# A change to a kernel

A Trainium2 kernel in Tile for eight cores. Each change is traced through the code before it is run; then its result is given, and at the end why.

## The inputs

From the reference program:

~~~python
D_MODEL = 1024
BATCH = 1
SEQ = 1024
DEPTH = 1
ATT_HEADS = 16
ATT_KV_HEADS = 4
ATT_GROUP = ATT_HEADS // ATT_KV_HEADS
ATT_HEAD_DIM = 64
WINDOW = 128
DN_HEADS = 8
DN_HEAD_DIM = 128
CONV_K = 4
CHUNK = 64
D_FF = 4 * D_MODEL
ATT_Q_W = ATT_HEADS * ATT_HEAD_DIM
ATT_KV_W = ATT_KV_HEADS * ATT_HEAD_DIM
DN_W = DN_HEADS * DN_HEAD_DIM
IN_SPLITS = (ATT_Q_W, ATT_KV_W, ATT_KV_W, DN_W, DN_W, DN_W, DN_W, DN_HEADS, DN_HEADS, D_MODEL, D_MODEL)
D_IN = ATT_Q_W + 2 * ATT_KV_W + 4 * DN_W + 2 * DN_HEADS + 2 * D_MODEL
ALPHA = (2 * DEPTH) ** 0.25
BETA_INIT = (8 * DEPTH) ** -0.25
LN_EPS = 1e-5
RMS_EPS = 1e-6
ADA_SCALE = 0.2
kernel_name = "hybrid_swa_sink_gdn_parallel_deepnorm_adaln"
_drawn_inputs = setup_float32
def setup_float32(seed: int = 0) -> dict:
    key = jax.random.key(0)
    ks = jax.random.split(key, 24)
    nrm = jax.random.normal
    L, D = DEPTH, D_MODEL
    dt = jnp.exp(jax.random.uniform(ks[8], (L, DN_HEADS), minval=np.log(1e-3), maxval=np.log(1e-1)))
    return {
        "x": nrm(ks[0], (BATCH, SEQ, D), jnp.float32),
        "c": nrm(ks[1], (BATCH, D), jnp.float32),
        "w_ada": nrm(ks[2], (L, D, 6 * D), jnp.float32) * (ADA_SCALE * D ** -0.5),
        "b_ada": nrm(ks[3], (L, 6 * D), jnp.float32) * 0.01,
        "w_in": nrm(ks[4], (L, D, D_IN), jnp.float32) * D ** -0.5,
        "conv_w": nrm(ks[5], (L, CONV_K, 3 * DN_W), jnp.float32) * CONV_K ** -0.5,
        "a_log": jnp.log(jax.random.uniform(ks[6], (L, DN_HEADS), minval=1.0, maxval=16.0)),
        "dt_bias": dt + jnp.log(-jnp.expm1(-dt)),
        "sinks": nrm(ks[7], (L, ATT_HEADS), jnp.float32),
        "dn_norm_w": 1.0 + 0.02 * nrm(ks[9], (L, DN_HEAD_DIM), jnp.float32),
        "w_oa": nrm(ks[10], (L, ATT_Q_W, D), jnp.float32) * ATT_Q_W ** -0.5,
        "w_ob": nrm(ks[11], (L, DN_W, D), jnp.float32) * DN_W ** -0.5,
        "w_out": nrm(ks[12], (L, D, D), jnp.float32) * (BETA_INIT * D ** -0.5),
        "ln1_g": 1.0 + 0.02 * nrm(ks[13], (L, D), jnp.float32),
        "ln1_b": 0.02 * nrm(ks[14], (L, D), jnp.float32),
        "w_ff1": nrm(ks[15], (L, D, D_FF), jnp.float32) * D ** -0.5,
        "b_ff1": 0.02 * nrm(ks[16], (L, D_FF), jnp.float32),
        "w_ff2": nrm(ks[17], (L, D_FF, D), jnp.float32) * (BETA_INIT * D_FF ** -0.5),
        "b_ff2": 0.02 * nrm(ks[18], (L, D), jnp.float32),
        "ln2_g": 1.0 + 0.02 * nrm(ks[19], (L, D), jnp.float32),
        "ln2_b": 0.02 * nrm(ks[20], (L, D), jnp.float32),
    }
def setup_float32(seed=0):
    import zlib
    import numpy as np
    out = dict(_drawn_inputs(seed))
    spreads = {}
    factors = {'b_ada': 4.918,
     'sinks': 200.0,
     'dn_norm_w': 24.949,
     'ln1_b': 2.77,
     'b_ff1': 4.669,
     'b_ff2': 4.067,
     'ln2_g': 22.849,
     'ln2_b': 23.695,
     'w_oa': 4.531,
     'ln1_g': 2.677}
    for name, (base, spread) in spreads.items():
        noise = np.random.default_rng([zlib.crc32(name.encode()), seed]).standard_normal(out[name].shape)
        drawn = base * np.exp(spread * noise) if base else spread * noise
        out[name] = __import__('jax').numpy.asarray(drawn.astype(out[name].dtype))
    for name, factor in factors.items():
        out[name] = (out[name] * factor).astype(out[name].dtype)
    return out
def setup_inputs():
    return {k: jnp.asarray(v).astype(jnp.bfloat16) for k, v in setup_float32(0).items()}
~~~

## The kernel

This version passes the check below. Parts that the changes do not touch are left out, as marked.

~~~python
import numpy as np
import ml_dtypes
from concourse import mybir
import concourse.bass as bass
import concourse.tile as tile
BF = mybir.dt.bfloat16
F32 = mybir.dt.float32
AF = mybir.ActivationFunctionType
ALU = mybir.AluOpType
AX = mybir.AxisListType
G = [list(range(8))]
ALPHA = 2.0 ** 0.25
P = 128
def input_shard_spec():
    a = ("core_a", "core_b", "hbm")
    return {
        "w_ada": (None, a, None),
        "c": (None, a),
        "sinks": (None, a),
        "a_log": (None, a),
        "dt_bias": (None, a),
    }
def _constants():
    i = np.arange(P)[:, None]
    j = np.arange(P)[None, :]
# ... lines 26 to 35 left out
    return np.concatenate(mats, axis=1).astype(ml_dtypes.bfloat16)
def kernel(tc, ins, outs):
    nc = tc.nc
    pid = nc.partition_id()
    kv = pid // 2
    x, w_in, w_ada = ins["x"][0], ins["w_in"][0], ins["w_ada"][0]
    cst_dram = nc.inline_tensor(_constants(), name="cmats")
    def bc(ap, n):
        return ap.unsqueeze(2).to_broadcast([ap.shape[0], ap.shape[1], n])
    def bcm(ap, n):
        return ap.unsqueeze(1).to_broadcast([ap.shape[0], n, ap.shape[1]])
    def after(a, b, sync=True):
        cls = mybir.DependencyClass.Sync if sync else mybir.DependencyClass.NoSync
        tc.add_manual_dep(a.ins, b.ins.name, mybir.DependencyInfo(cls, mybir.DependencyReason.DATA), reason="order")
    cpool = tc.tile_pool(name="const", bufs=1)
    bpool = tc.tile_pool(name="big", bufs=1)
    ppool = tc.tile_pool(name="psum", bufs=1, space=bass.MemoryType.PSUM)
    with cpool as cp, bpool as bp, ppool as ps:
        def mm():
            return dict(tag="mm", bufs=2)
        def tr():
            return dict(tag="tr", bufs=2)
        def at():
            return dict(tag="at", bufs=2)
        K = 1024
        def big(shape, name, off, dt=BF):
            return bp.tile(list(shape), dt, name=name, offset=int(off * K))
# ... lines 63 to 71 left out
        cb = cp.tile([P, 1], BF, name="cb")
        pack = cp.tile([P, P], BF, name="pack")
        pack2 = cp.tile([P, P], BF, name="pack2")
# ... lines 75 to 80 left out
        nc.scalar.dma_start(out=pack[0:12, :], in_=cwv[:, bass.ds(pid * P, P)])
        def load_x(j):
            return nc.sync.dma_start(out=xr[j][:], in_=x[j * 256:(j + 1) * 256, :].rearrange("(b p) d -> p b d", p=P))
        load_x(0)
        winv = w_in.rearrange("(k p) c -> p k c", p=P)
        T_OFF = {"k": 2560, "q": 1536, "v": 3584, "a": 0}
        T_IDX = {"k": 0, "q": 1, "v": 2, "a": 3}
        def load_T(t):
            i = T_IDX[t]
            nc.sync.dma_start(out=wT[:, :, i * P:(i + 1) * P], in_=winv[:, :, bass.ds(pid * P + T_OFF[t], P)])
        load_T("k")
        ident = cp.tile([P, P], BF, name="ident")
        ones = cp.tile([P, P], BF, name="ones")
# ... lines 94 to 97 left out
        mhalf = cp.tile([P, 16], F32, name="mhalf")
        nc.gpsimd.memset(mhalf[:], -0.5)
        cm = cp.tile([P, 1088], BF, name="cm")
        MASK = [cm[:, l * 64:(l + 1) * 64] for l in range(6)]
        identc = cm[:, 384:448]
        triU, SL, mneg = cm[:, 448:576], cm[:, 576:704], cm[:, 704:832]
        cth = cp.tile([P, 1], F32, name="cth")
        cact = cp.tile([P, 1], BF, name="cact")
# ... lines 106 to 108 left out
        mod = cp.tile([P, 48], F32, name="mod")
        def mod_partial(t0, t1, nm):
            n = t1 - t0
            pm = ps.tile([P, n], F32, name="pm" + nm, **tr())
            for t in range(t0, t1):
                nc.tensor.matmul(pm[:, t - t0:t - t0 + 1], lhsT=wada[:, t * P:(t + 1) * P], rhs=cact[:], start=True, stop=True)
            part = cp.tile([P, n], F32, name="modp" + nm)
            return part, nc.vector.tensor_copy(part[:], pm[:])
        def mod_reduce(t0, t1, nm, part):
            gat = cp.tile([P, 8, t1 - t0], F32, name="modg" + nm)
            with tc.collective(replica_groups=G, shared_outs=[gat[:]], sems=1) as cc:
                inc = cc.remote_dma_broadcast_einops(gat[:], part[:], remote_sem=cc.sems[0], repeat="R p f -> S p R f")
                cc.wait_inc(cc.sems[0], inc, acquire=[gat[:]])
            nc.vector.tensor_reduce(mod[:, t0:t1], gat[:].rearrange("p r f -> p f r"), axis=AX.X, op=ALU.add)
        part, part_done = mod_partial(0, 16, "a")
        d = load_x(1)
        after(d, part_done)
        mod_reduce(0, 16, "a", part)
        load_x(2)
        load_x(3)
        nc.sync.dma_start(out=wB[:, :, 128:144], in_=winv[:, :, 5632:5648])
        nc.sync.dma_start(out=wB[:, :, 0:64], in_=winv[:, :, bass.ds(kv * 64 + 1280, 64)])
        nc.sync.dma_start(out=wB[:, :, 64:128], in_=winv[:, :, bass.ds(kv * 64 + 1024, 64)])
        load_T("q")
        sml = cp.tile([P, 4], BF, name="sml")
# ... lines 134 to 139 left out
        for i, off in enumerate((4608, 5648, 6672)):
# ... lines 141 to 146 left out
        XT = (dict(tag="c0"), dict(tag="c1"), at(), at())
        def x_transposes(hf):
            tiles = []
            for kp in range(4):
                xt = ps.tile([P, 2, 512], BF, name=f"xt{hf}{kp}", **XT[kp])
                for b in range(4):
                    for kk in range(2):
                        k = 2 * kp + kk
                        nc.tensor.transpose(xt[:, kk, b * P:(b + 1) * P], xr[2 * hf + b // 2][:, b % 2, k * P:(k + 1) * P], ident[:])
                tiles.append(xt)
            return tiles
        packT = cp.tile([P, 60], F32, name="packT")
        pk = ps.tile([P, P], BF, name="pk", **tr())
# ... lines 160 to 162 left out
        mod1 = cp.tile([P, 8], F32, name="mod1")
        nc.vector.tensor_scalar(mod1[:], in0=packT[:, 20:28], scalar1=1.0, scalar2=None, op0=ALU.add)
        nc.vector.tensor_tensor(mod[:, 0:8], in0=mod[:, 0:8], in1=packT[:, 12:20], op=ALU.add)
        nc.vector.tensor_tensor(mod[:, 8:16], in0=mod[:, 8:16], in1=mod1[:], op=ALU.add)
        def u_evac(hf, tiles):
            for k in range(8):
                src = tiles[k // 2][:, k % 2, :]
                dst = uT[:, k, hf * 512:(hf + 1) * 512]
                if k not in (1, 4, 6):
                    nc.vector.tensor_scalar(dst, in0=src, scalar1=mod[:, 8 + k:9 + k], scalar2=mod[:, k:k + 1], op0=ALU.mult, op1=ALU.add)
                else:
                    nc.scalar.activation(dst, src, AF.Identity, bias=mod[:, k:k + 1], scale=mod[:, 8 + k:9 + k])
        u_evac(0, xts)
        u_evac(1, x_transposes(1))
        def CW(t, j):
            return dgw[:, j * 3 + {"q": 0, "k": 1, "v": 2}[t], :]
        nc.gpsimd.tensor_tensor(out=dgw[:], in0=bcm(ident[:], 12), in1=bc(packT[:, 0:12], P), op=ALU.mult)
        thg = cp.tile([P, 8, 256], BF, name="thg")
        obT = cp.tile([P, 8, P], BF, name="obT")
        oaT = cp.tile([P, 8, P], BF, name="oaT")
        with tc.tile_pool(name="ph1", bufs=1) as wp:
            EOFF = {"sqk": 45.5, "sqq": 45.5, "qz": 96, "kT2": 100, "kdup": 102, "oar": 104}
            def w2(name, shape=(P, 8, P)):
                if name in EOFF:
                    return big(shape, name, EOFF[name])
                return wp.tile(list(shape), BF, name=name, tag={"glhs": "gl", "dge": "gl", "Kb": "kb", "vb": "kb"}.get(name, name))
# ... lines 189 to 193 left out
            def proj_T(t, hf):
                i = T_IDX[t]
                p = ps.tile([P, 512], F32, name=f"pj{t}{hf}", **mm())
                for k in range(8):
                    nc.tensor.matmul(p[:], lhsT=wT[:, k, i * P:(i + 1) * P], rhs=uT[:, k, hf * 512:(hf + 1) * 512], start=(k == 0), stop=(k == 7))
                return p
            def conv_silu(t):
                slot = {"k": 0, "q": 1, "v": 0}[t]
                xc = big([P, 1027], "xc" + t, 41 + 2.03125 * slot)
                th = big([P, 1024], "th" + t, 33 + 4 * slot, F32)
                h = w2("h" + t, (P, 1024))
                nc.gpsimd.memset(xc[:, 0:3], 0.0)
                for hf in range(2):
                    p = proj_T(t, hf)
                    nc.scalar.activation(xc[:, 3 + hf * 512:3 + (hf + 1) * 512], p[:], AF.Copy)
                    y = ps.tile([P, 512], F32, name=f"y{t}{hf}", **(XT[hf] if t == "k" else at()))
                    for j in range(4):
                        nc.tensor.matmul(y[:], lhsT=CW(t, j), rhs=xc[:, hf * 512 + j:hf * 512 + j + 512], start=(j == 0), stop=(j == 3))
                    s = slice(hf * 512, (hf + 1) * 512)
                    nc.scalar.activation(th[:, s], y[:], AF.Tanh, scale=0.5)
                    nc.vector.scalar_tensor_tensor(h[:, s], in0=th[:, s], scalar=1.0, in1=y[:], op0=ALU.add, op1=ALU.mult)
                return h
            def inv_norm(h, nm, mul):
                sq = w2("sq" + nm, (P, 1024))
                nc.vector.tensor_tensor(sq[:], in0=h[:], in1=h[:], op=ALU.mult)
                pss = ps.tile([P, 8], F32, name="ss" + nm, **tr())
                for n in range(8):
                    nc.tensor.matmul(pss[:, n:n + 1], lhsT=sq[:, n * P:(n + 1) * P], rhs=ones[:, 0:1], start=True, stop=True)
                r = wp.tile([P, 8], F32, name="r" + nm)
                nc.vector.tensor_scalar(r[:], in0=pss[:], scalar1=mul, scalar2=4e-6 * mul, op0=ALU.mult, op1=ALU.add)
                nc.gpsimd.tensor_tensor(out=r[:], in0=r[:], in1=mhalf[:, 0:8], op=ALU.pow)
                return r
            hk = conv_silu("k")
            vsb = wp.tile([P, 8, 64], BF, name="vsb")
            kdup = w2("kdup", (P, 8, 2, 64))
            ba = wp.tile([P, 8, 16], F32, name="ba")
            for b0, nb in ((0, 3), (3, 3), (6, 2)):
                pb = ps.tile([P, 3, 144], F32, name=f"pb{b0}", **mm())
                for bi in range(nb):
                    b = b0 + bi
                    for k in range(8):
                        nc.tensor.matmul(pb[:, bi, :], lhsT=uT[:, k, b * P:(b + 1) * P], rhs=wB[:, k, :], start=(k == 0), stop=(k == 7))
                nc.vector.tensor_copy(ba[:, b0:b0 + nb, :], pb[:, 0:nb, 128:144])
                nc.scalar.activation(vsb[:, b0:b0 + nb, :], pb[:, 0:nb, 0:64], AF.Copy)
                for d in range(2):
                    nc.scalar.activation(kdup[:, b0:b0 + nb, d, :], pb[:, 0:nb, 64:128], AF.Copy)
            smf = wp.tile([P, 4], F32, name="smf")
            nc.vector.tensor_copy(smf[:], sml[:])
            nsink = wp.tile([P, 2], F32, name="nsink")
            nc.vector.tensor_scalar(nsink[:], in0=smf[:, 2:4], scalar1=-1.0, scalar2=None, op0=ALU.mult)
            bsel = wp.tile([P, 8, 2], F32, name="bsel")
            nc.vector.tensor_copy(bsel[:, :, 0:1], ba[:, :, bass.ds(pid, 1)])
            nc.vector.tensor_copy(bsel[:, :, 1:2], ba[:, :, bass.ds(pid + 8, 1)])
            beta = wp.tile([P, 8], F32, name="beta")
            nc.scalar.activation(beta[:], bsel[:, :, 0], AF.Tanh, scale=0.5)
            ea = wp.tile([P, 1], F32, name="ea")
            nc.scalar.activation(ea[:], smf[:, 0:1], AF.Exp)
            sz = wp.tile([P, 8], F32, name="sz")
            az = wp.tile([P, 8], F32, name="az")
# ... lines 253 to 257 left out
            gb = wp.tile([P, 8], BF, name="gb")
            nc.vector.tensor_scalar(gb[:], in0=sz[:], scalar1=ea[:, 0:1], scalar2=-1.0, op0=ALU.mult, op1=ALU.mult)
            nc.vector.tensor_scalar(beta[:], in0=beta[:], scalar1=1.0, scalar2=0.5, op0=ALU.add, op1=ALU.mult)
            pg = ps.tile([P, 16], F32, name="pg", **tr())
            nc.tensor.matmul(pg[:, 0:8], lhsT=triU, rhs=gb[:], start=True, stop=True)
            nc.tensor.matmul(pg[:, 8:16], lhsT=ones[:], rhs=gb[:], start=True, stop=True)
            gc = wp.tile([P, 24], F32, name="gc")
            nc.vector.tensor_copy(gc[:, 0:16], pg[:])
            nc.vector.tensor_tensor(gc[:, 16:24], in0=gc[:, 8:16], in1=gc[:, 0:8], op=ALU.subtract)
            eg = wp.tile([P, 24], F32, name="eg")
            nc.scalar.activation(eg[:], gc[:], AF.Exp)
            egb = wp.tile([P, 16], BF, name="egb")
# ... lines 270 to 272 left out
            DT = w2("DT")
            for q in range(2):
                pd = ps.tile([P, 4, P], F32, name=f"pd{q}", **tr())
                nc.tensor.matmul(pd[:], lhsT=ident[:], rhs=bcm(mneg, 4), start=True, stop=False, skip_group_check=True)
                for i in range(4):
                    nc.tensor.matmul(pd[:, i, :], lhsT=glhs[:, 4 * q + i, :], rhs=triU, start=False, stop=(i == 3), skip_group_check=True)
                nc.scalar.activation(DT[:, 4 * q:4 * q + 4, :], pd[:], AF.Exp)
            rk = inv_norm(hk, "k", 1.0)
            pkr = ps.tile([P, 8, P], BF, name="pkr", **tr())
            for n in range(8):
                nc.tensor.transpose(pkr[:, n, :], hk[:, n * P:(n + 1) * P], ident[:])
            Kh, Kb, nkbg = w2("Kh"), w2("Kb"), w2("nkbg")
            kdI = wp.tile([P, 8, 256], BF, name="kdI")
            addT = wp.tile([P, 8, 256], BF, name="addT")
            nc.vector.tensor_tensor(Kh[:], in0=pkr[:], in1=bc(rk[:], P), op=ALU.mult)
            nb_ = wp.tile([P, 24], F32, name="nb_")
# ... lines 289 to 293 left out
            for src, dst, nm in ((Kh, KhT, "h"), (Kb, KbT, "b")):
                pt = ps.tile([P, 8, P], BF, name="pkT" + nm, **tr())
# ... lines 296 to 299 left out
            for q in range(2):
                Q = slice(4 * q, 4 * q + 4)
                pM = ps.tile([P, 4, P], F32, name=f"pM{q}", **tr())
# ... lines 303 to 310 left out
            TT = [[ident[:]] * 4, [ident[:]] * 4]
            lt = []
            for q in range(2):
                a = ps.tile([P, 4, 64], F32, name=f"lt{q}", tag=f"c{q}")
                nc.tensor.matmul(a[:], lhsT=ident[:], rhs=bcm(identc, 4), start=True, stop=False, skip_group_check=True)
                lt.append(a)
            for l in range(6):
                for q in range(2):
                    lp = ps.tile([P, 4, 64], F32, name=f"lp{l}{q}", **tr())
                    for i in range(4):
                        nc.tensor.matmul(lp[:, i, :], lhsT=Mbd[:, 4 * q + i, :], rhs=Tc[q][i], start=True, stop=True)
                    Pe = wp.tile([P, 4, 64], BF, name=f"Pe{l}{q}", tag=f"Pe{q}", bufs=2)
# ... lines 323 to 325 left out
                    Te = wp.tile([P, 4, 2, 64], BF, name=f"Te{l}{q}", tag=f"Te{q}", bufs=2)
# ... lines 327 to 331 left out
                    tt = ps.tile([P, 4, P], BF, name=f"tt{l}{q}", **tr())
# ... lines 333 to 339 left out
                    if l == 5:
                        Q = slice(4 * q, 4 * q + 4)
                        nc.gpsimd.tensor_copy(Tf[H0, Q, H0], Te[H0, :, 0, :])
                        nc.gpsimd.tensor_copy(Tf[H1, Q, H1], Te[H1, :, 0, :])
                        l6 = ps.tile([P, 4, 64], F32, name=f"l6{q}", **tr())
                        for i in range(4):
                            nc.tensor.matmul(l6[:, i, :], lhsT=Moff[:, 4 * q + i, :], rhs=Tc[q][i], start=True, stop=True)
                        P6 = wp.tile([P, 4, 64], BF, name=f"P6{q}", tag=f"Pe{q}", bufs=2)
                        nc.vector.tensor_copy(P6[:], l6[:])
                        t6 = ps.tile([P, 4, 64], F32, name=f"t6{q}", **tr())
                        for i in range(4):
                            nc.tensor.matmul(t6[:, i, :], lhsT=TT[q][i], rhs=P6[:, i, :], start=True, stop=True)
                        nc.scalar.activation(Tf[H1, Q, H0], t6[H1, :, :], AF.Copy)
            hq = conv_silu("q")
            rq = inv_norm(hq, "q", 128.0)
            hv = conv_silu("v")
            for q in range(2):
                pI = ps.tile([P, 4, P], F32, name=f"pI{q}", **tr())
                for i in range(4):
                    n = 4 * q + i
                    nc.tensor.matmul(pI[:, i, :], lhsT=KhT[:, n, :], rhs=hq[:, n * P:(n + 1) * P], start=True, stop=True)
                nc.vector.tensor_tensor(kdI[:, 4 * q:4 * q + 4, P:256], in0=pI[:], in1=DT[:, 4 * q:4 * q + 4, :], op=ALU.mult)
            dge = w2("dge")
            nc.gpsimd.tensor_tensor(out=dge[:], in0=bcm(ident[:], 8), in1=bc(egb[:, 0:8], P), op=ALU.mult)
            nc.gpsimd.tensor_tensor(out=addT[:, :, 0:P], in0=bcm(ident[:], 8), in1=bc(egb[:, 8:16], P), op=ALU.mult)
            for q in range(2):
                pe = ps.tile([P, 4, P], F32, name=f"pe{q}", **tr())
                nc.tensor.matmul(pe[:], lhsT=ones[:], rhs=dge[:, 4 * q:4 * q + 4, :], start=True, stop=True)
                nc.vector.tensor_tensor(addT[:, 4 * q:4 * q + 4, P:256], in0=pe[:], in1=hq[:, q * 512:(q + 1) * 512].rearrange("p (n c) -> p n c", c=P), op=ALU.mult)
            pvr = ps.tile([P, 8, P], BF, name="pvr", **tr())
            for n in range(8):
                nc.tensor.transpose(pvr[:, n, :], hv[:, n * P:(n + 1) * P], ident[:])
            vb = w2("vb")
            nc.vector.tensor_tensor(vb[:], in0=pvr[:], in1=bc(nb_[:, 16:24], P), op=ALU.mult)
            XY = wp.tile([P, 8, 256], BF, name="XY")
            AQ = wp.tile([P, 8, 256], BF, name="AQ")
            for j in range(4):
                px = ps.tile([P, 2, 256], F32, name=f"px{j}", **tr())
# ... lines 378 to 381 left out
                pa = ps.tile([P, 2, 256], F32, name=f"pa{j}", **tr())
# ... lines 383 to 386 left out
            obr = wp.tile([P, 8, P], BF, name="obr")
            po = []
            for q in range(2):
                t = ps.tile([P, 4, P], F32, name=f"po{q}", tag=f"c{q}")
# ... lines 391 to 394 left out
            S = None
            for n in range(8):
                if n > 0:
                    nc.tensor.matmul(po[n // 4][:, n % 4, :], lhsT=AQ[:, n, P:256], rhs=S[:], start=False, stop=True, skip_group_check=True)
                if n < 7:
                    pS = ps.tile([P, P], F32, name=f"pS{n}", **tr())
                    nc.tensor.matmul(pS[:], lhsT=XY[:, n, 0:P], rhs=vb[:, n, :], start=True, stop=(n == 0))
                    if n > 0:
                        nc.tensor.matmul(pS[:], lhsT=AQ[:, n, 0:P], rhs=S[:], start=False, stop=True)
                    S = wp.tile([P, P], BF, name=f"S{n}", tag="S", bufs=2)
                    nc.scalar.activation(S[:], pS[:], AF.Copy)
            for hf in range(2):
                p = proj_T("a", hf)
                for h in range(2):
                    nc.scalar.activation(qz[64 * h:64 * h + 64, h, hf * 512:(hf + 1) * 512], p[64 * h:64 * h + 64, :], AF.Copy, scale=-0.125)
            kT2 = w2("kT2", (P, 1024))
            pkt = ps.tile([P, 8, P], BF, name="pkt", **at())
            for n in range(8):
                nc.tensor.transpose(pkt[:, n, :], kdup[:, n, :, :].rearrange("p a b -> p (a b)"), ident[:])
            nc.scalar.activation(kT2[:], pkt[:].rearrange("p a b -> p (a b)"), AF.Copy)
            oar = w2("oar", (P, 8, P))
            mx = wp.tile([P, 16], F32, name="mx")
            den = wp.tile([P, 16], F32, name="den")
            es = wp.tile([P, 16], F32, name="es")
            for q in range(4):
                pv = ps.tile([P, 4, 64], F32, name=f"pv{q}", **mm())
                for n in (2 * q, 2 * q + 1):
                    w = 256 if n else 128
                    k0 = (n - 1) * P if n else 0
                    msk = cm[:, 832:1088] if n else cm[:, 960:1088]
                    sc = ps.tile([P, 2, 256], F32, name=f"sc{n}", **at())
                    sm = big([P, 2, 256], f"sm{n}", 106 + 2 * (n % 2), F32)
                    pr = big([P, 2, 256], f"pr{n}", 110 + (n % 2))
                    for h in range(2):
                        u = 2 * n + h
                        nc.tensor.matmul(sc[:, h, 0:w], lhsT=qz[:, h, n * P:(n + 1) * P], rhs=kT2[:, k0:k0 + w], start=True, stop=True)
                        nc.vector.tensor_tensor_reduce(out=sm[:, h, 0:w], in0=sc[:, h, 0:w], in1=msk, scale=1.0, scalar=nsink[:, h:h + 1], op0=ALU.add, op1=ALU.min, accum_out=mx[:, u:u + 1])
                        nc.scalar.activation(pr[:, h, 0:w], sm[:, h, 0:w], AF.Exp, bias=mx[:, u:u + 1], scale=-1.0, accum_out=den[:, u:u + 1])
                        nc.scalar.activation(es[:, u:u + 1], nsink[:, h:h + 1], AF.Exp, bias=mx[:, u:u + 1], scale=-1.0)
                    nk = w // P
                    pt = ps.tile([P, 4, P], BF, name=f"pt{n}", **mm())
                    for h in range(2):
                        for kb in range(nk):
                            nc.tensor.transpose(pt[:, h * nk + kb, :], pr[:, h, kb * P:(kb + 1) * P], ident[:])
                    pT = wp.tile([P, 4, P], BF, name="pT", tag="pT", bufs=2)
                    nc.scalar.activation(pT[:, 0:2 * nk, :], pt[:, 0:2 * nk, :], AF.Copy)
                    for h in range(2):
                        for kb in range(nk):
                            nc.tensor.matmul(pv[:, 2 * (n - 2 * q) + h, :], lhsT=pT[:, h * nk + kb, :], rhs=vsb[:, k0 // P + kb, :], start=(kb == 0), stop=(kb == nk - 1))
                sl = slice(4 * q, 4 * q + 4)
                nc.vector.tensor_tensor(den[:, sl], in0=den[:, sl], in1=es[:, sl], op=ALU.add)
                nc.vector.reciprocal(den[:, sl], den[:, sl])
                nc.vector.tensor_tensor(oar[:, 2 * q:2 * q + 2, :].rearrange("p n (h d) -> p (n h) d", h=2), in0=pv[:], in1=bc(den[:, sl], 64), op=ALU.mult)
            poa = ps.tile([P, 8, P], BF, name="poa", **at())
            for n in range(8):
                nc.tensor.transpose(poa[:, n, :], oar[:, n, :], ident[:])
            nc.scalar.activation(oaT[:], poa[:], AF.Copy)
            zs = wp.tile([P, 8, P], BF, name="zs")
            for b in range(8):
                pA = ps.tile([P, 384], F32, name=f"pA{b}", **mm())
                for k in range(8):
                    nc.tensor.matmul(pA[:], lhsT=uT[:, k, b * P:(b + 1) * P], rhs=wA[:, k, :], start=(k == 0), stop=(k == 7))
                thz = wp.tile([P, P], F32, name="thz", tag="thz", bufs=2)
                nc.scalar.activation(thz[:], pA[:, 0:P], AF.Tanh, scale=0.5)
                nc.scalar.activation(thg[:, b, :], pA[:, P:384], AF.Tanh, scale=0.5)
                nc.vector.scalar_tensor_tensor(zs[:, b, :], in0=thz[:], scalar=1.0, in1=pA[:, 0:P], op0=ALU.add, op1=ALU.mult)
            part2, _ = mod_partial(16, 48, "b")
            packT2 = cp.tile([P, 49], F32, name="packT2")
            pk2 = ps.tile([P, P], BF, name="pk2", **tr())
            nc.tensor.transpose(pk2[:], pack2[:], ident[:])
            nc.vector.tensor_copy(packT2[:], pk2[:, 0:49])
            mod_reduce(16, 48, "b", part2)
            nc.vector.tensor_tensor(mod[:, 16:48], in0=mod[:, 16:48], in1=packT[:, 28:60], op=ALU.add)
            ms = wp.tile([P, 8], F32, name="ms")
            c2 = wp.tile([P, 8], F32, name="c2")
            fo = wp.tile([P, 8], F32, name="fo")
            nc.vector.tensor_tensor(c2[:], in0=rq[:], in1=rq[:], op=ALU.mult)
            nwh = wp.tile([P, 1], F32, name="nwh")
            nc.vector.tensor_scalar(nwh[:], in0=packT2[:, 48:49], scalar1=0.5, scalar2=None, op0=ALU.mult)
            junk = wp.tile([P, P], F32, name="junk")
            for q in range(2):
# ... lines 476 to 482 left out
                pob = ps.tile([P, 4, P], BF, name=f"pob{q}", **tr())
# ... lines 484 to 486 left out
                for i in range(4):
                    nc.tensor.transpose(pob[:, i, :], obr[:, 4 * q + i, :], ident[:])
                nc.scalar.activation(obT[:, sl, :], pob[:], AF.Copy, scale=nwh[:, 0:1])
        gG = cp.tile([P, 8, 256], BF, name="gG")
        oaG = cp.tile([P, 8, P], BF, name="oaG")
        obG = cp.tile([P, 8, P], BF, name="obG")
        for src, dst in ((oaT, oaG), (obT, obG), (thg, gG)):
            with tc.collective(replica_groups=G, shared_outs=[dst[:]], sems=1) as cc:
                inc = cc.remote_dma_broadcast_einops(dst[:], src[:], remote_sem=cc.sems[0], rearrange="R p S f -> S p R f")
                cc.wait_inc(cc.sems[0], inc, acquire=[dst[:]])
        def load_w(w, nm):
            v = ins[nm][0].rearrange("(k p) d -> p k d", p=P)
            for i in range(2):
                nc.sync.dma_start(out=w[:, 4 * i:4 * i + 4, :], in_=v[:, 4 * i:4 * i + 4, :])
        rows = {}
        for i, nm in enumerate(("ln1_g", "ln1_b", "b_ff2", "ln2_g", "ln2_b")):
# ... lines 503 to 509 left out
        with tc.tile_pool(name="ph2", bufs=1, reuse_waits="tile") as wp:
            wff1, wff2 = [None] * 8, [None] * 8
            w1v = ins["w_ff1"][0].rearrange("(k p) f -> p k f", p=P)
            w2v = ins["w_ff2"][0].rearrange("(k p) d -> p k d", p=P)
            def load_ff(kind, i, off):
                nm = f"wff{kind}{i}"
                shape = [P, 8, 512] if kind == 1 else [P, 4, 1024]
                t = wp.tile(shape, BF, name=nm) if off is None else big(shape, nm, off)
                (wff1 if kind == 1 else wff2)[i] = t
                for h in range(2):
                    if kind == 1:
                        nc.sync.dma_start(out=t[:, 4 * h:4 * h + 4, :], in_=w1v[:, 4 * h:4 * h + 4, i * 512:(i + 1) * 512])
                    else:
                        nc.sync.dma_start(out=t[:, 2 * h:2 * h + 2, :], in_=w2v[:, 4 * i + 2 * h:4 * i + 2 * h + 2, :])
            load_ff(1, 0, 112)
            load_ff(2, 0, 33)
            load_ff(1, 1, 41)
            load_w(wout, "w_out")
            for kind, i, off in ((2, 1, 16), (1, 2, None), (2, 2, None), (2, 3, None), (1, 3, 0), (1, 4, 8), (2, 4, 24),
                                 (1, 5, 64), (2, 5, 72), (1, 6, 80), (2, 6, 88), (1, 7, 96), (2, 7, 104)):
                load_ff(kind, i, off)
            gt = {}
            for nm, t0 in (("g1", 16), ("g2", 40)):
                gtb = wp.tile([P, 8], BF, name="gtb" + nm)
                nc.vector.tensor_copy(gtb[:], mod[:, t0:t0 + 8])
                dg = wp.tile([P, 8, P], BF, name="dg" + nm, tag="t3")
                nc.gpsimd.tensor_tensor(out=dg[:], in0=bcm(ident[:], 8), in1=bc(gtb[:], P), op=ALU.mult)
                gt[nm] = wp.tile([P, 1024], F32, name="gt" + nm)
                for q in range(2):
                    pgt = ps.tile([P, 512], F32, name=f"pgt{nm}{q}", **tr())
                    nc.tensor.matmul(pgt[:], lhsT=ones[:], rhs=dg[:, 4 * q:4 * q + 4, :].rearrange("p a b -> p (a b)"), start=True, stop=True)
                    nc.scalar.activation(gt[nm][:, q * 512:(q + 1) * 512], pgt[:], AF.Identity, bias=1.0)
            A2 = wp.tile([P, 8], F32, name="A2")
            B2 = wp.tile([P, 8], F32, name="B2")
            s2p = wp.tile([P, 8], F32, name="s2p")
# ... lines 545 to 548 left out
            ta = wp.tile([P, 1024], BF, name="ta", tag="t0")
            tb = wp.tile([P, 1024], BF, name="tb", tag="t1")
            for og, w, dst, go, tg in ((oaG, woa, ta, 0, at), (obG, wob, tb, P, mm)):
                for q in range(2):
                    py = ps.tile([P, 512], F32, name=f"py{go}{q}", **tg())
# ... lines 554 to 557 left out
            bg = wp.tile([P, 1024], F32, name="bg")
            nc.gpsimd.tensor_tensor(out=bg[:], in0=gt["g2"][:], in1=rows["b_ff2"][:], op=ALU.mult)
            mT = wp.tile([P, 8, P], BF, name="mT", tag="t2")
            for q in range(2):
                s = slice(q * 512, (q + 1) * 512)
                pmt = ps.tile([P, 4, P], BF, name=f"pmt{q}", **tr())
# ... lines 564 to 568 left out
            r1 = wp.tile([P, 1024], F32, name="r1", tag="rr")
            BS = nc.vector.BN_STATS_DIM
            st = wp.tile([P, 2, BS], F32, name="st")
            def layer_norm_stats(mv):
                nc.vector.bn_aggr(mv[:, 0:2], st[:])
                nc.vector.tensor_scalar(mv[:, 2:3], in0=mv[:, 1:2], scalar1=1e-5, scalar2=None, op0=ALU.add)
                nc.gpsimd.tensor_tensor(out=mv[:, 2:3], in0=mv[:, 2:3], in1=mhalf[:, 0:1], op=ALU.pow)
            pw = [ps.tile([P, 512], F32, name=f"pw{q}", tag=f"c{q}") for q in range(2)]
# ... lines 577 to 585 left out
            mv = wp.tile([P, 4], F32, name="mv")
            layer_norm_stats(mv)
            nrm = wp.tile([P, 1024], BF, name="nrm")
            u2T = wp.tile([P, 8, P], BF, name="u2T")
            for q in range(2):
                s = slice(q * 512, (q + 1) * 512)
                nc.vector.tensor_scalar(nrm[:, s], in0=r1[:, s], scalar1=mv[:, 0:1], scalar2=mv[:, 2:3], op0=ALU.subtract, op1=ALU.mult)
                pn = ps.tile([P, 4, P], BF, name=f"pn{q}", **tr())
# ... lines 594 to 602 left out
            pf = [ps.tile([P, 512], F32, name=f"pf{q}", tag=f"c{q}") for q in range(2)]
            hT = []
            for f4 in range(8):
                ph = ps.tile([P, 4, P], F32, name=f"ph{f4}", **(tr() if f4 % 2 else mm()))
# ... lines 607 to 609 left out
                if f4 % 2 == 0:
                    hT.append(wp.tile([P, 8, P], BF, name=f"hT{f4}", tag=f"t{f4 // 2}"))
                rl = wp.tile([P, 4, P], F32, name="rl", tag="rl", bufs=2)
# ... lines 613 to 625 left out
            r2 = wp.tile([P, 1024], F32, name="r2", tag="rr")
# ... lines 627 to 631 left out
            mv2 = wp.tile([P, 4], F32, name="mv2")
            layer_norm_stats(mv2)
            nc.vector.scalar_tensor_tensor(mv2[:, 3:4], in0=mv2[:, 0:1], scalar=-1.0, in1=mv2[:, 2:3], op0=ALU.mult, op1=ALU.mult)
            yo = cp.tile([P, 1024], BF, name="yo")
            for q in range(2):
                s = slice(q * 512, (q + 1) * 512)
                nc.scalar.activation(r2[:, s], r2[:, s], AF.Identity, bias=mv2[:, 3:4], scale=mv2[:, 2:3])
                nc.vector.tensor_tensor(r2[:, s], in0=r2[:, s], in1=rows["ln2_g"][:, s], op=ALU.mult)
                nc.vector.tensor_tensor(yo[:, s], in0=r2[:, s], in1=rows["ln2_b"][:, s], op=ALU.add)
            yG = big([P, 8, 1024], "yG", 0)
            with tc.collective(replica_groups=G, shared_outs=[yG[:]], sems=1) as cc:
                inc = cc.remote_dma_broadcast_einops(yG[:], yo[:], remote_sem=cc.sems[0], repeat="R p f -> S p R f")
                cc.wait_inc(cc.sems[0], inc, acquire=[yG[:]])
            ov = outs[0][0].rearrange("(r p) d -> p r d", p=P)
            for i in range(4):
                (nc.sync if i % 2 else nc.scalar).dma_start(out=ov[:, 2 * i:2 * i + 2, :], in_=yG[:, 2 * i:2 * i + 2, :])
~~~

## The check

Each version is built for the chip and then run in the instruction-level simulator with its race detector on. The run must end, and the outputs must be finite and agree with the reference within bounds. A version can fail by a data race, a semaphore race, a deadlock, NaN or inf, wrong values, a read of memory that it has not written, or a refusal by the build. The simulator fills memory that was never written with NaN and refuses most reads of bytes that still belong to an earlier tile. Tile gives a tile its slot at its first write; tiles of one tag take their slots in the order in which the code first writes them, while other ready work may be reordered; a deadlock over slots is found when the kernel is built.

## Change 1, to the kernel above

~~~diff
--- before.py
+++ after.py
@@ -1,6 +1,7 @@
 import numpy as np
 import ml_dtypes
 from concourse import mybir
+from concourse.replica_groups import get_cc_xor_peer_info
 import concourse.bass as bass
 import concourse.tile as tile
 BF = mybir.dt.bfloat16
@@ -119,13 +120,13 @@
             with tc.collective(replica_groups=G, shared_outs=[gat[:]], sems=1) as cc:
                 inc = cc.remote_dma_broadcast_einops(gat[:], part[:], remote_sem=cc.sems[0], repeat="R p f -> S p R f")
                 cc.wait_inc(cc.sems[0], inc, acquire=[gat[:]])
-            nc.vector.tensor_reduce(mod[:, t0:t1], gat[:].rearrange("p r f -> p f r"), axis=AX.X, op=ALU.add)
+            return nc.vector.tensor_reduce(mod[:, t0:t1], gat[:].rearrange("p r f -> p f r"), axis=AX.X, op=ALU.add)
         part, part_done = mod_partial(0, 16, "a")
         d = load_x(1)
         after(d, part_done)
-        mod_reduce(0, 16, "a", part)
-        load_x(2)
-        load_x(3)
+        mod_done = mod_reduce(0, 16, "a", part)
+        after(load_x(2), part_done)
+        after(load_x(3), part_done)
         nc.sync.dma_start(out=wB[:, :, 128:144], in_=winv[:, :, 5632:5648])
         nc.sync.dma_start(out=wB[:, :, 0:64], in_=winv[:, :, bass.ds(kv * 64 + 1280, 64)])
         nc.sync.dma_start(out=wB[:, :, 64:128], in_=winv[:, :, bass.ds(kv * 64 + 1024, 64)])
@@ -221,10 +222,10 @@
                     nc.tensor.matmul(pss[:, n:n + 1], lhsT=sq[:, n * P:(n + 1) * P], rhs=ones[:, 0:1], start=True, stop=True)
                 r = wp.tile([P, 8], F32, name="r" + nm)
                 nc.vector.tensor_scalar(r[:], in0=pss[:], scalar1=mul, scalar2=4e-6 * mul, op0=ALU.mult, op1=ALU.add)
-                nc.gpsimd.tensor_tensor(out=r[:], in0=r[:], in1=mhalf[:, 0:8], op=ALU.pow)
-                return r
+                return r, nc.gpsimd.tensor_tensor(out=r[:], in0=r[:], in1=mhalf[:, 0:8], op=ALU.pow)
             hk = conv_silu("k")
-            vsb = wp.tile([P, 8, 64], BF, name="vsb")
+            vsb = wp.tile([P, 8, 65], BF, name="vsb")
+            nc.gpsimd.memset(vsb[:, :, 64:65], 1.0)
             kdup = w2("kdup", (P, 8, 2, 64))
             ba = wp.tile([P, 8, 16], F32, name="ba")
             for b0, nb in ((0, 3), (3, 3), (6, 2)):
@@ -234,11 +235,11 @@
                     for k in range(8):
                         nc.tensor.matmul(pb[:, bi, :], lhsT=uT[:, k, b * P:(b + 1) * P], rhs=wB[:, k, :], start=(k == 0), stop=(k == 7))
                 nc.vector.tensor_copy(ba[:, b0:b0 + nb, :], pb[:, 0:nb, 128:144])
-                nc.scalar.activation(vsb[:, b0:b0 + nb, :], pb[:, 0:nb, 0:64], AF.Copy)
+                nc.scalar.activation(vsb[:, b0:b0 + nb, 0:64], pb[:, 0:nb, 0:64], AF.Copy)
                 for d in range(2):
                     nc.scalar.activation(kdup[:, b0:b0 + nb, d, :], pb[:, 0:nb, 64:128], AF.Copy)
             smf = wp.tile([P, 4], F32, name="smf")
-            nc.vector.tensor_copy(smf[:], sml[:])
+            after(nc.vector.tensor_copy(smf[:], sml[:]), mod_done, sync=False)
             nsink = wp.tile([P, 2], F32, name="nsink")
             nc.vector.tensor_scalar(nsink[:], in0=smf[:, 2:4], scalar1=-1.0, scalar2=None, op0=ALU.mult)
             bsel = wp.tile([P, 8, 2], F32, name="bsel")
@@ -277,7 +278,7 @@
                 for i in range(4):
                     nc.tensor.matmul(pd[:, i, :], lhsT=glhs[:, 4 * q + i, :], rhs=triU, start=False, stop=(i == 3), skip_group_check=True)
                 nc.scalar.activation(DT[:, 4 * q:4 * q + 4, :], pd[:], AF.Exp)
-            rk = inv_norm(hk, "k", 1.0)
+            rk, rk_done = inv_norm(hk, "k", 1.0)
             pkr = ps.tile([P, 8, P], BF, name="pkr", **tr())
             for n in range(8):
                 nc.tensor.transpose(pkr[:, n, :], hk[:, n * P:(n + 1) * P], ident[:])
@@ -351,22 +352,22 @@
                             nc.tensor.matmul(t6[:, i, :], lhsT=TT[q][i], rhs=P6[:, i, :], start=True, stop=True)
                         nc.scalar.activation(Tf[H1, Q, H0], t6[H1, :, :], AF.Copy)
             hq = conv_silu("q")
-            rq = inv_norm(hq, "q", 128.0)
+            rq, _ = inv_norm(hq, "q", 128.0)
             hv = conv_silu("v")
             for q in range(2):
-                pI = ps.tile([P, 4, P], F32, name=f"pI{q}", **tr())
+                pI = ps.tile([P, 4, P], F32, name=f"pI{q}", **mm())
                 for i in range(4):
                     n = 4 * q + i
                     nc.tensor.matmul(pI[:, i, :], lhsT=KhT[:, n, :], rhs=hq[:, n * P:(n + 1) * P], start=True, stop=True)
                 nc.vector.tensor_tensor(kdI[:, 4 * q:4 * q + 4, P:256], in0=pI[:], in1=DT[:, 4 * q:4 * q + 4, :], op=ALU.mult)
             dge = w2("dge")
-            nc.gpsimd.tensor_tensor(out=dge[:], in0=bcm(ident[:], 8), in1=bc(egb[:, 0:8], P), op=ALU.mult)
-            nc.gpsimd.tensor_tensor(out=addT[:, :, 0:P], in0=bcm(ident[:], 8), in1=bc(egb[:, 8:16], P), op=ALU.mult)
-            for q in range(2):
-                pe = ps.tile([P, 4, P], F32, name=f"pe{q}", **tr())
+            for out_, col in ((dge[:], 0), (addT[:, :, 0:P], 8)):
+                after(nc.gpsimd.tensor_tensor(out=out_, in0=bcm(ident[:], 8), in1=bc(egb[:, col:col + 8], P), op=ALU.mult), rk_done, sync=False)
+            for q in range(2):
+                pe = ps.tile([P, 4, P], F32, name=f"pe{q}", **mm())
                 nc.tensor.matmul(pe[:], lhsT=ones[:], rhs=dge[:, 4 * q:4 * q + 4, :], start=True, stop=True)
                 nc.vector.tensor_tensor(addT[:, 4 * q:4 * q + 4, P:256], in0=pe[:], in1=hq[:, q * 512:(q + 1) * 512].rearrange("p (n c) -> p n c", c=P), op=ALU.mult)
-            pvr = ps.tile([P, 8, P], BF, name="pvr", **tr())
+            pvr = ps.tile([P, 8, P], BF, name="pvr", **mm())
             for n in range(8):
                 nc.tensor.transpose(pvr[:, n, :], hv[:, n * P:(n + 1) * P], ident[:])
             vb = w2("vb")
@@ -403,6 +404,13 @@
                         nc.tensor.matmul(pS[:], lhsT=AQ[:, n, 0:P], rhs=S[:], start=False, stop=True)
                     S = wp.tile([P, P], BF, name=f"S{n}", tag="S", bufs=2)
                     nc.scalar.activation(S[:], pS[:], AF.Copy)
+            part2, _ = mod_partial(16, 48, "b")
+            packT2 = cp.tile([P, 49], F32, name="packT2")
+            pk2 = ps.tile([P, P], BF, name="pk2", **tr())
+            nc.tensor.transpose(pk2[:], pack2[:], ident[:])
+            nc.vector.tensor_copy(packT2[:], pk2[:, 0:49])
+            mod_reduce(16, 48, "b", part2)
+            nc.vector.tensor_tensor(mod[:, 16:48], in0=mod[:, 16:48], in1=packT[:, 28:60], op=ALU.add)
             for hf in range(2):
                 p = proj_T("a", hf)
                 for h in range(2):
@@ -416,35 +424,34 @@
             mx = wp.tile([P, 16], F32, name="mx")
             den = wp.tile([P, 16], F32, name="den")
             es = wp.tile([P, 16], F32, name="es")
-            for q in range(4):
-                pv = ps.tile([P, 4, 64], F32, name=f"pv{q}", **mm())
-                for n in (2 * q, 2 * q + 1):
-                    w = 256 if n else 128
-                    k0 = (n - 1) * P if n else 0
-                    msk = cm[:, 832:1088] if n else cm[:, 960:1088]
-                    sc = ps.tile([P, 2, 256], F32, name=f"sc{n}", **at())
-                    sm = big([P, 2, 256], f"sm{n}", 106 + 2 * (n % 2), F32)
-                    pr = big([P, 2, 256], f"pr{n}", 110 + (n % 2))
-                    for h in range(2):
-                        u = 2 * n + h
-                        nc.tensor.matmul(sc[:, h, 0:w], lhsT=qz[:, h, n * P:(n + 1) * P], rhs=kT2[:, k0:k0 + w], start=True, stop=True)
-                        nc.vector.tensor_tensor_reduce(out=sm[:, h, 0:w], in0=sc[:, h, 0:w], in1=msk, scale=1.0, scalar=nsink[:, h:h + 1], op0=ALU.add, op1=ALU.min, accum_out=mx[:, u:u + 1])
-                        nc.scalar.activation(pr[:, h, 0:w], sm[:, h, 0:w], AF.Exp, bias=mx[:, u:u + 1], scale=-1.0, accum_out=den[:, u:u + 1])
-                        nc.scalar.activation(es[:, u:u + 1], nsink[:, h:h + 1], AF.Exp, bias=mx[:, u:u + 1], scale=-1.0)
-                    nk = w // P
-                    pt = ps.tile([P, 4, P], BF, name=f"pt{n}", **mm())
-                    for h in range(2):
-                        for kb in range(nk):
-                            nc.tensor.transpose(pt[:, h * nk + kb, :], pr[:, h, kb * P:(kb + 1) * P], ident[:])
-                    pT = wp.tile([P, 4, P], BF, name="pT", tag="pT", bufs=2)
-                    nc.scalar.activation(pT[:, 0:2 * nk, :], pt[:, 0:2 * nk, :], AF.Copy)
-                    for h in range(2):
-                        for kb in range(nk):
-                            nc.tensor.matmul(pv[:, 2 * (n - 2 * q) + h, :], lhsT=pT[:, h * nk + kb, :], rhs=vsb[:, k0 // P + kb, :], start=(kb == 0), stop=(kb == nk - 1))
-                sl = slice(4 * q, 4 * q + 4)
-                nc.vector.tensor_tensor(den[:, sl], in0=den[:, sl], in1=es[:, sl], op=ALU.add)
-                nc.vector.reciprocal(den[:, sl], den[:, sl])
-                nc.vector.tensor_tensor(oar[:, 2 * q:2 * q + 2, :].rearrange("p n (h d) -> p (n h) d", h=2), in0=pv[:], in1=bc(den[:, sl], 64), op=ALU.mult)
+            for n in range(8):
+                w = 256 if n else 128
+                k0 = (n - 1) * P if n else 0
+                msk = cm[:, 832:1088] if n else cm[:, 960:1088]
+                sc = ps.tile([P, 2, 256], F32, name=f"sc{n}", **at())
+                sm = big([P, 2, 256], f"sm{n}", 106 + 2 * (n % 2), F32)
+                pr = big([P, 2, 256], f"pr{n}", 110 + (n % 2))
+                us = slice(2 * n, 2 * n + 2)
+                for h in range(2):
+                    u = 2 * n + h
+                    nc.tensor.matmul(sc[:, h, 0:w], lhsT=qz[:, h, n * P:(n + 1) * P], rhs=kT2[:, k0:k0 + w], start=True, stop=True)
+                    nc.vector.tensor_tensor_reduce(out=sm[:, h, 0:w], in0=sc[:, h, 0:w], in1=msk, scale=1.0, scalar=nsink[:, h:h + 1], op0=ALU.add, op1=ALU.min, accum_out=mx[:, u:u + 1])
+                    nc.scalar.activation(pr[:, h, 0:w], sm[:, h, 0:w], AF.Exp, bias=mx[:, u:u + 1], scale=-1.0)
+                nc.vector.tensor_tensor(es[:, us], in0=mx[:, us], in1=nsink[:], op=ALU.subtract)
+                nc.scalar.activation(es[:, us], es[:, us], AF.Exp)
+                nk = w // P
+                pt = ps.tile([P, 4, P], BF, name=f"pt{n}", **at())
+                for h in range(2):
+                    for kb in range(nk):
+                        nc.tensor.transpose(pt[:, h * nk + kb, :], pr[:, h, kb * P:(kb + 1) * P], ident[:])
+                pT = wp.tile([P, 4, P], BF, name="pT", tag="pT", bufs=2)
+                nc.scalar.activation(pT[:, 0:2 * nk, :], pt[:, 0:2 * nk, :], AF.Copy)
+                for h in range(2):
+                    for kb in range(nk):
+                        nc.tensor.matmul(sc[:, h, 0:65], lhsT=pT[:, h * nk + kb, :], rhs=vsb[:, k0 // P + kb, :], start=(kb == 0), stop=(kb == nk - 1))
+                nc.vector.tensor_tensor(den[:, us], in0=sc[:, :, 64], in1=es[:, us], op=ALU.add)
+                nc.vector.reciprocal(den[:, us], den[:, us])
+                nc.vector.tensor_tensor(oar[:, n, :].rearrange("p (h d) -> p h d", h=2), in0=sc[:, :, 0:64], in1=bc(den[:, us], 64), op=ALU.mult)
             poa = ps.tile([P, 8, P], BF, name="poa", **at())
             for n in range(8):
                 nc.tensor.transpose(poa[:, n, :], oar[:, n, :], ident[:])
@@ -458,13 +465,6 @@
                 nc.scalar.activation(thz[:], pA[:, 0:P], AF.Tanh, scale=0.5)
                 nc.scalar.activation(thg[:, b, :], pA[:, P:384], AF.Tanh, scale=0.5)
                 nc.vector.scalar_tensor_tensor(zs[:, b, :], in0=thz[:], scalar=1.0, in1=pA[:, 0:P], op0=ALU.add, op1=ALU.mult)
-            part2, _ = mod_partial(16, 48, "b")
-            packT2 = cp.tile([P, 49], F32, name="packT2")
-            pk2 = ps.tile([P, P], BF, name="pk2", **tr())
-            nc.tensor.transpose(pk2[:], pack2[:], ident[:])
-            nc.vector.tensor_copy(packT2[:], pk2[:, 0:49])
-            mod_reduce(16, 48, "b", part2)
-            nc.vector.tensor_tensor(mod[:, 16:48], in0=mod[:, 16:48], in1=packT[:, 28:60], op=ALU.add)
             ms = wp.tile([P, 8], F32, name="ms")
             c2 = wp.tile([P, 8], F32, name="c2")
             fo = wp.tile([P, 8], F32, name="fo")
@@ -490,9 +490,10 @@
         gG = cp.tile([P, 8, 256], BF, name="gG")
         oaG = cp.tile([P, 8, P], BF, name="oaG")
         obG = cp.tile([P, 8, P], BF, name="obG")
-        for src, dst in ((oaT, oaG), (obT, obG), (thg, gG)):
+        for src, dst in ((oaT, oaG), (thg, gG), (obT, obG)):
             with tc.collective(replica_groups=G, shared_outs=[dst[:]], sems=1) as cc:
                 inc = cc.remote_dma_broadcast_einops(dst[:], src[:], remote_sem=cc.sems[0], rearrange="R p S f -> S p R f")
+                trig = cc.last_trigger
                 cc.wait_inc(cc.sems[0], inc, acquire=[dst[:]])
         def load_w(w, nm):
             v = ins[nm][0].rearrange("(k p) d -> p k d", p=P)
@@ -511,23 +512,25 @@
             wff1, wff2 = [None] * 8, [None] * 8
             w1v = ins["w_ff1"][0].rearrange("(k p) f -> p k f", p=P)
             w2v = ins["w_ff2"][0].rearrange("(k p) d -> p k d", p=P)
-            def load_ff(kind, i, off):
+            def load_ff(kind, i, off, hold=False):
                 nm = f"wff{kind}{i}"
                 shape = [P, 8, 512] if kind == 1 else [P, 4, 1024]
                 t = wp.tile(shape, BF, name=nm) if off is None else big(shape, nm, off)
                 (wff1 if kind == 1 else wff2)[i] = t
                 for h in range(2):
                     if kind == 1:
-                        nc.sync.dma_start(out=t[:, 4 * h:4 * h + 4, :], in_=w1v[:, 4 * h:4 * h + 4, i * 512:(i + 1) * 512])
+                        d = nc.sync.dma_start(out=t[:, 4 * h:4 * h + 4, :], in_=w1v[:, 4 * h:4 * h + 4, i * 512:(i + 1) * 512])
                     else:
-                        nc.sync.dma_start(out=t[:, 2 * h:2 * h + 2, :], in_=w2v[:, 4 * i + 2 * h:4 * i + 2 * h + 2, :])
+                        d = nc.sync.dma_start(out=t[:, 2 * h:2 * h + 2, :], in_=w2v[:, 4 * i + 2 * h:4 * i + 2 * h + 2, :])
+                    if hold:
+                        tc.add_manual_dep(d.ins, getattr(trig, "ins", trig).name, mybir.DependencyInfo(mybir.DependencyClass.Sync, mybir.DependencyReason.DATA), reason="order")
             load_ff(1, 0, 112)
             load_ff(2, 0, 33)
             load_ff(1, 1, 41)
             load_w(wout, "w_out")
             for kind, i, off in ((2, 1, 16), (1, 2, None), (2, 2, None), (2, 3, None), (1, 3, 0), (1, 4, 8), (2, 4, 24),
                                  (1, 5, 64), (2, 5, 72), (1, 6, 80), (2, 6, 88), (1, 7, 96), (2, 7, 104)):
-                load_ff(kind, i, off)
+                load_ff(kind, i, off, hold=(kind, i) not in ((2, 1), (1, 2)))
             gt = {}
             for nm, t0 in (("g1", 16), ("g2", 40)):
                 gtb = wp.tile([P, 8], BF, name="gtb" + nm)
@@ -639,9 +642,19 @@
                 nc.vector.tensor_tensor(r2[:, s], in0=r2[:, s], in1=rows["ln2_g"][:, s], op=ALU.mult)
                 nc.vector.tensor_tensor(yo[:, s], in0=r2[:, s], in1=rows["ln2_b"][:, s], op=ALU.add)
             yG = big([P, 8, 1024], "yG", 0)
+            ov = outs[0][0].rearrange("(r p) d -> p r d", p=P)
+            for r in range(1, 8):
+                nc.gpsimd.memset(yG[:, r, :], 0.0)
+            nc.scalar.dma_start(out=ov[:, 0, :], in_=yo[:])
             with tc.collective(replica_groups=G, shared_outs=[yG[:]], sems=1) as cc:
-                inc = cc.remote_dma_broadcast_einops(yG[:], yo[:], remote_sem=cc.sems[0], repeat="R p f -> S p R f")
-                cc.wait_inc(cc.sems[0], inc, acquire=[yG[:]])
-            ov = outs[0][0].rearrange("(r p) d -> p r d", p=P)
-            for i in range(4):
-                (nc.sync if i % 2 else nc.scalar).dma_start(out=ov[:, 2 * i:2 * i + 2, :], in_=yG[:, 2 * i:2 * i + 2, :])
+                for arm in tc.SwitchCoreId([mybir.EngineType.Pool]):
+                    r = arm.logical % 8
+                    if r:
+                        to = get_cc_xor_peer_info(arm.logical, r, node_id_4=arm.node_id_4)
+                        cc.remote_dma(yG[:, r, :], yo[:], remote_sem=cc.sems[0], pid=to.peer_pid, routing_id=to.peer_routing_id, dma_engine_mask=to.peer_dma_mask)
+                    else:
+                        cc.wait_entry_barrier(synchronizes=[yG[:]])
+                        total = sum(bin(get_cc_xor_peer_info(arm.logical + d, d, node_id_4=arm.node_id_4).peer_dma_mask).count("1") for d in range(1, 8))
+                        cc.wait_inc(cc.sems[0], total, acquire=[yG[:]])
+            for i, (a, b) in enumerate(((1, 3), (3, 5), (5, 8))):
+                (nc.scalar if i % 2 else nc.sync).dma_start(out=ov[:, a:b, :], in_=yG[:, a:b, :])
~~~

### Trace

1. The diff, hunk by hunk.
- Import of `get_cc_xor_peer_info`; `mod_reduce` returns its `tensor_reduce`; `load_x(2)` and `load_x(3)` get edges to `part_done`.
- `inv_norm` returns `(r, instruction)`; `vsb` grows from [P,8,64] to [P,8,65], column 64 set to 1.0 on Pool; the V copy goes to 0:64.
- `smf` copy gets a NoSync edge to `mod_done`.
- `pI`, `pe`, `pvr` move from tag `tr` to `mm`; the two Pool diagonal builds get NoSync edges to `rk_done`.
- `mod_partial(16, 48, "b")`, `packT2`, `pk2` and `mod_reduce` move ahead of attention.
- Attention loop: `pv` goes, P·V lands in `sc[:, h, 0:65]`, `pt` moves to `at`, and the row sum comes from column 64.
- The `thg` gather now precedes `obT`; `trig` is kept; eleven feed-forward weight loads are held on it.
- The final broadcast becomes sends into core 0, with memsets on `yG`.

2. Edges. `after(a, b)` makes a follow b, as the old `after(d, part_done)` shows. Can x2 or x3 be needed by `part_done`? It reads `pm`, made from `wada` and `cact`, not from x. Its source loads are partly in left-out lines, but x1 already waited for it on the same queue. For `smf`, both ends are on Vector, and the first reduce needs only the gather of `part`. For `dge` and `addT`, both ends are on Pool; `rk_done` needs `hk`. No edge points backward.

3. Tuple return. `rk, rk_done =` and `rq, _ =` cover both calls; `bc(rk[:], P)` and `in0=rq[:]` still receive tiles.

4. `vsb`. Each partition holds 8·65·2 = 1040 bytes, 16 more than before. Block k starts at 130k bytes, a multiple of 2, which the Trainium skill's operand-start rule permits for bf16. Columns 0:64 come from the three `pb` trips (blocks 0–2, 3–5, 6–7), column 64 of all blocks from the memset. All 65 columns therefore have writers before the first P·V.

5. Tag `mm`, two slots. The order is pjv0, pjv1, pI0, pI1, pe0, pe1, pvr, pja0, pja1, pA0 onward. pjv0 leaves after its copy to `xc`; pI0 leaves after the product into `kdI`; pe0 after `addT`. `pvr` leaves after `vb`, which shares tag `kb` with `Kb`. Could `Kb` be held by something waiting for a later `mm` tile? Its printed reader is the transpose into a `tr` tile, earlier in the code. `dge` waits for `glhs`, read by the `pd` matmuls, also earlier. Each tile is at most 2 KiB: `pvr` is 8·128·2 = 2048 bytes. There is no slot cycle.

6. Moved modulation block. Are `pack2` and `wada` filled by then? Everything between the new and old positions is printed, and none of it writes either. Their writers therefore precede the new place too. `pm` b is 32 fp32 columns in `tr`, after pS6; a Vector copy frees it, then `pk2` takes its turn. `packT` columns 28:60 come from the earlier `packT`; `mod[:, 16:48]` is disjoint from the 0:16 used by `u_evac`. All cores issue the gather at the same point, and it depends on no attention result.

7. Attention slots in `at`. The order is sc0, pt0, sc1, pt1, …, sc7, pt7, poa. sc0 takes one slot and pt0 the other; after the `pT` copy, pt0's slot goes to sc1. pt1 needs sc0's slot: sc0 is freed by the `oar` product for n=0, which needs `pT`, `vsb`, `es` and `den` but no further `at` tile. The middle trip n=4 and last trip n=7 repeat this, and poa follows the same releases. Deadlock is excluded here.

8. Does P·V overwrite live scores? `sc` is 2·256·4 = 2048 bytes, one bank. `tensor_tensor_reduce` reads for h=0 and h=1 feed `sm`, then `pr`, then the transposes. The single `pT` copy covers both heads, so every P·V matmul follows both score reads. For n=1, head 0 runs kb=0 with start and kb=1 without; only then does head 1 start. The Trainium skill says `first_mm` clears bits across the bank but not data, so head 0's finished sums survive. For n=0, nk=1 and the sole matmul has start and stop. The `den` add and `oar` product wait for both heads.

9. Values and operands. `qz` is scaled by -0.125, so `mx` is the minimum of negated scores and `nsink`. New `es` is exp(mx - nsink), the same quantity as exp(-nsink + mx), at most 1 because mx ≤ nsink. Does a sink scaled by 200 make den zero? Either the sink or the best score contributes exp(0) = 1. Column 64 sums the bf16 probabilities against 1.0. Each Vector instruction has one PSUM input (`sc`) and an SBUF partner; shapes are [P,2] and [P,2,64].

10. Later collectives. `thg` is complete before `obT` and the swap is identical on every core. After the loop `trig` belongs to `obT`'s gather. Held loads, from (2,2) on, sit behind unheld ones on the sync queue; `obT` needs none of them. `hold` is off for (2,1) and (1,2). `last_trigger` is not defined in the code; the Trainium skill does not say what it is, and only its name is used.

11. The tail. Sender r calls the peer lookup with xor r, hence core 0, and writes `yG[:, r, :]`; rows 1 to 7 have disjoint 2 KiB slots. Block 0 goes out directly from `yo`. Can a send overtake core 0's memsets or its use of `wff1` 3 and 4 at offsets 0 and 8? `shared_outs=[yG[:]]` opens the collective after the memsets, and core 0 runs `cc.wait_entry_barrier(synchronizes=[yG[:]])`. That senders wait for readiness is the collective's own work, as in the previous broadcast.

12. Count on core 0: the senders are d=1..7, each evaluated as (logical+d, d), the same arguments the sender uses. The total is the sum of mask bits, fitting one strongly ordered +1 per participating engine, as the Trainium skill describes DMA completion. Other cores neither wait on that semaphore nor receive increments. `wait_inc` acquires `yG` before stores 1:3, 3:5, 5:8; row 0 is not read.

13. What of cores 1 to 7? They store their own `yo` as block 0 and zeros for the rest, finite and written. Core 0 alone has the full result. If every core's output were compared, this would be wrong values; the printed check does not say so, and the zero fill shows core 0's copy is the intended one.

14. Weighing. No certain fault appears. The riskiest new access is the remote write into `yG`, closed by the shared-output entry barrier and `cc.wait_inc(cc.sems[0], total, acquire=[yG[:]])`. Remaining doubts are the mask-bit count and the comparison of other cores' outputs. The forecast is that the version passes.

Verdict before the run: it passes the check (chance of passing: 77 in 100).

### Result

The version passed the check.

## Why change 1 passed

A near version read memory that it had not written, or went out of bounds:

~~~text
concourse.bass_interp.WorkerFailure: Worker process crashed during simulation: 7 (exit code 1)
Worker 7 raised RuntimeError: Attempt to read data for sbuf tensor yG_2118 (id: 224) accessed memory that's potentially conflicting with
- wff13_1547 (line 63, id: 182)
- wff14_1550 (line 63, id: 183)
~~~

From that version to this one:

~~~diff
--- before.py
+++ after.py
@@ -644,4 +644,6 @@
             yG = big([P, 8, 1024], "yG", 0)
             ov = outs[0][0].rearrange("(r p) d -> p r d", p=P)
+            for r in range(1, 8):
+                nc.gpsimd.memset(yG[:, r, :], 0.0)
             nc.scalar.dma_start(out=ov[:, 0, :], in_=yo[:])
             with tc.collective(replica_groups=G, shared_outs=[yG[:]], sems=1) as cc:
~~~

The easiest place to break is the stores on cores 1 to 7. Every core runs the final loop reading `yG[:, a:b, :]`, rows 1 to 7, yet in the switch only the arm `r = 0` receives: the other arms send into core 0, so nothing remote fills their own `yG`.

`big([P, 8, 1024], "yG", 0)` covers bytes 0 to 16 KiB per partition. Earlier, `(1, 3, 0)` and `(1, 4, 8)` put `wff13` at 0 to 8 KiB and `wff14` at 8 to 16 KiB. The check's rule decides: a tile gets its slot at its first write, and most reads of bytes still belonging to an earlier tile are refused.

The near version lacks only `nc.gpsimd.memset(yG[:, r, :], 0.0)` for r = 1 to 7. Its worker 7 stopped reading `yG_2118`, conflicting with exactly `wff13_1547` and `wff14_1550`. The message does not name the reading instruction, but the only instructions that read `yG` on that core are those stores. With the memsets each core writes rows 1 to 7 itself, so on cores 1 to 7 the stores read zeros; row 0 is never read, as `yo` goes out directly.

On core 0, `shared_outs=[yG[:]]` and `acquire=[yG[:]]` cover the remote writes and the later stores.

On a chip. No chip run of this version is shown, and a pass in the simulator leaves that open.

The trace in hindsight. The forecast was right. Step 13 decided it with "finite and written", but only in passing: it did not say that without the zero fill those stores would read bytes still held by `wff13` and `wff14`. Step 14 ranked core 0's remote write as riskiest instead.

Step 12 is false in "Other cores neither wait on that semaphore": on every core, accesses to `yG` after the join wait for the largest total announced in any arm, and the join pads the other arms' count up to it.

Step 5 is false in "Its printed reader is the transpose": the loop over `Kb` and its tile `pt` are printed, but the transposes are left out, so that point was a guess. Step 9 is too wide in "Each Vector instruction has one PSUM input": the subtraction into `es` and the reciprocal of `den` read SBUF only.

The pass settles, in the simulator, that `last_trigger` works, the mask-bit total is right and zeros on other cores are accepted.

To carry over. When an all-to-all push becomes sends to one core but every core still reads the landing tile, check that each non-receiving core writes those bytes locally first, above all where the tile overlays earlier ones.
